# A change to a kernel

A Trainium2 kernel in Tile. Each change is traced through the code before it is run; then its result is given, and at the end why.

## The inputs

From the reference program:

~~~python
D_MODEL = 1024
BATCH = 1
SEQ = 256
DEPTH = 2
CHUNK = 64
D_FF = 2816
CONV_W = D_MODEL
CONV_K = 3
CONV_GROUPS = 16
POOL_W = D_MODEL
POOL_WINDOWS = (2, 4, 8, 16)
POOL_GROUPS = len(POOL_WINDOWS)
POOL_GC = POOL_W // POOL_GROUPS
N_BRANCH = 2
IN_COLS = 3 * CONV_W + POOL_W + N_BRANCH * D_MODEL
EPS = 1e-6
kernel_name = "hybrid_conv_pool_gated_macaron"
_drawn_inputs = setup_inputs
def setup_inputs(seed: int = 0) -> dict:
    key = jax.random.key(seed)
    ks = jax.random.split(key, 24)
    f32 = jnp.float32
    def nrm(k, shape, fan_in):
        return jax.random.normal(k, shape, f32) * (fan_in ** -0.5)
    def gain(k, shape):
        return 1.0 + 0.05 * jax.random.normal(k, shape, f32)
    L = DEPTH
    return {
        "x": jax.random.normal(ks[0], (BATCH, SEQ, D_MODEL), f32),
        "ffn1_pre": gain(ks[1], (L, D_MODEL)),
        "ffn1_post": gain(ks[2], (L, D_MODEL)),
        "ffn1_w_gate_up": nrm(ks[3], (L, D_MODEL, 2 * D_FF), D_MODEL),
        "ffn1_w_down": nrm(ks[4], (L, D_FF, D_MODEL), D_FF),
        "mix_pre": gain(ks[5], (L, D_MODEL)),
        "mix_post": gain(ks[6], (L, D_MODEL)),
        "w_in": nrm(ks[7], (L, D_MODEL, IN_COLS), D_MODEL),
        "b_gate": 0.01 * jax.random.normal(ks[8], (L, N_BRANCH * D_MODEL), f32),
        "conv_w": nrm(ks[9], (L, CONV_K, CONV_W), CONV_K),
        "w_conv_out": nrm(ks[10], (L, CONV_W, D_MODEL), CONV_W),
        "w_pool_group": nrm(ks[11], (L, POOL_GROUPS, POOL_GC, POOL_GC), POOL_GC),
        "b_pool_group": 0.01 * jax.random.normal(ks[12], (L, POOL_GROUPS, POOL_GC), f32),
        "pool_scale": gain(ks[13], (L, POOL_W)),
        "w_pool_out": nrm(ks[14], (L, POOL_W, D_MODEL), POOL_W),
        "w_o": nrm(ks[15], (L, D_MODEL, D_MODEL), D_MODEL),
        "ffn2_pre": gain(ks[16], (L, D_MODEL)),
        "ffn2_post": gain(ks[17], (L, D_MODEL)),
        "ffn2_w_gate_up": nrm(ks[18], (L, D_MODEL, 2 * D_FF), D_MODEL),
        "ffn2_w_down": nrm(ks[19], (L, D_FF, D_MODEL), D_FF),
    }
def setup_inputs(seed=0):
    import zlib
    import numpy as np
    out = dict(_drawn_inputs(seed))
    spreads = {}
    factors = {'b_gate': 8.0, 'b_pool_group': 7.442}
    for name, (base, spread) in spreads.items():
        noise = np.random.default_rng([zlib.crc32(name.encode()), seed]).standard_normal(out[name].shape)
        drawn = base * np.exp(spread * noise) if base else spread * noise
        out[name] = __import__('jax').numpy.asarray(drawn.astype(out[name].dtype))
    for name, factor in factors.items():
        out[name] = (out[name] * factor).astype(out[name].dtype)
    return out
~~~

## The kernel

This version passes the check below.

~~~python
from contextlib import ExitStack
import numpy as np
import concourse.bass as bass
import concourse.tile as tile
from concourse import mybir
from concourse._compat import with_exitstack
from concourse.masks import make_identity
F32 = mybir.dt.float32
F32R = mybir.dt.float32r
BF16 = mybir.dt.bfloat16
AF = mybir.ActivationFunctionType
ALU = mybir.AluOpType
P = 128
T = 256
D = 1024
DFF = 2816
DEPTH = 2
KT = D // P
NB = T // P
CC = 256
CHUNK = KT * CC
NFU = DFF // CC
WINDOWS = (2, 4, 8, 16)
PAD = 16
EPS = 1e-6
LOOK = 4
NFILL = 3
TAIL = 3
TURN1 = (5, 6)
WARM = 13
TURN0 = (8, 10)
F_BG, F_CW, F_PB, F_PS, F_N = 0, 16, 40, 48, 56
class InOrder:
    def __init__(self, tc, engine):
        self.tc, self.engine = tc, engine
    def __getattr__(self, name):
        f = getattr(self.engine, name)
        return lambda *a, **kw: self.tc.keep_in_program_order(f(*a, **kw))
@with_exitstack
def trunk(ctx: ExitStack, tc: tile.TileContext, x, gains, feat, wgu1, wd1, win, wco, wpg, wpo, wo, wgu2, wd2, out):
    nc = tc.nc
    pe, act, dve = (InOrder(tc, e) for e in (nc.tensor, nc.scalar, nc.vector))
    const = ctx.enter_context(tc.tile_pool(name="const", bufs=1))
    raws = ctx.enter_context(tc.tile_pool(name="raws", bufs=5))
    whi = ctx.enter_context(tc.tile_pool(name="whi", bufs=LOOK + 1))
    wlo = ctx.enter_context(tc.tile_pool(name="wlo", bufs=LOOK + 1))
    acts = ctx.enter_context(tc.tile_pool(name="acts", bufs=12))
    xts = ctx.enter_context(tc.tile_pool(name="xts", bufs=1))
    gns = ctx.enter_context(tc.tile_pool(name="gns", bufs=2))
    wide = ctx.enter_context(tc.tile_pool(name="wide", bufs=1))
    tmp = ctx.enter_context(tc.tile_pool(name="tmp", bufs=2))
    small = ctx.enter_context(tc.tile_pool(name="small", bufs=4))
    psum = ctx.enter_context(tc.tile_pool(name="psum", bufs=8, space=bass.MemoryType.PSUM))
    def bank():
        return psum.tile([P, 512], F32, name="ps")
    HALF = (slice(0, 512), slice(512, 1024))
    xs = [const.tile([P, D], F32, name=f"x{b}") for b in range(NB)]
    def load_x(b):
        for h in HALF:
            nc.sync.dma_start(xs[b][:, h], x[b * P : (b + 1) * P, h])
    ident = const.tile([P, P], F32, name="ident")
    make_identity(nc, ident)
    mhalf = const.tile([P, 1], F32, name="mhalf")
    nc.gpsimd.memset(mhalf, -0.5)
    invc = const.tile([P, PAD], F32, name="invc")
    for i in range(PAD):
        nc.gpsimd.memset(invc[:, i : i + 1], 1.0 / (i + 1))
    stream = []
    for l in range(DEPTH):
        for wgu, wd in ((wgu1, wd1), (wgu2, wd2)):
            if wgu is wgu2:
                stream += [("in", l, c) for c in (16, 17, 18, 19)]
                for j in range(4):
                    stream += [("in", l, 4 + j), ("in", l, 8 + j), ("in", l, j)]
                stream += [("in", l, c) for c in (12, 13, 14, 15, 20, 21, 22, 23)]
                stream += [("pg", l, 0)]
                stream += [("co", l, j) for j in range(4)]
                stream += [("po", l, j) for j in range(4)]
                stream += [("o", l, j) for j in range(4)]
            n = 1 if wgu is wgu1 else 2
            stream += [(f"gu{n}", l, c) for c in range(2 * NFU)]
            stream += [(f"d{n}", l, c) for c in range(NFU)]
    src = {"gu1": wgu1, "d1": wd1, "gu2": wgu2, "d2": wd2, "in": win, "co": wco, "pg": wpg, "po": wpo, "o": wo}
    ready = {}
    state = {"issued": 0, "used": 0}
    def issue(now=True):
        i = state["issued"]
        state["issued"] = i + 1
        name, l, c = stream[i]
        hi = whi.tile([P, CHUNK], F32R, name="hi")
        lo = wlo.tile([P, CHUNK], F32R, name="lo")
        h = CHUNK // 2
        for s in range(2):
            sl = slice(s * h, (s + 1) * h)
            raw = raws.tile([P, h], F32, name="raw")
            nc.sync.dma_start(raw, src[name][l, c, :, sl])
            parts.append(lambda sl=sl, raw=raw: act.copy(hi[:, sl], raw))
            parts.append(
                lambda sl=sl, raw=raw: dve.tensor_tensor(lo[:, sl], raw, hi[:, sl].bitcast(F32), op=ALU.subtract)
            )
        ready[i] = (hi, lo)
        if now:
            part(4)
    parts = []
    def part(n=1):
        for _ in range(n):
            if parts:
                parts.pop(0)()
    def chunk(name, held=0):
        i = state["used"]
        assert stream[i][0] == name, (stream[i], name)
        state["used"] = i + 1
        top_up(held + 1)
        return ready.pop(i)
    def top_up(held):
        part(len(parts))
        while state["issued"] < min(state["used"] + LOOK + 1 - held, len(stream)):
            part(len(parts))
            issue(False)
    def split(dst, src_ap, between=0):
        hi, lo = dst
        act.copy(hi, src_ap)
        part(between)
        dve.tensor_tensor(lo, src_ap, hi.bitcast(F32), op=ALU.subtract)
    def feat_product(name, acts_hl):
        ps = [bank(), bank()]
        whi_, wlo_ = (t.rearrange("p (k c) -> p k c", c=CC) for t in chunk(name))
        for i in range(2):
            cs = slice(i * P, (i + 1) * P)
            for k in range(KT):
                both, ah, _ = acts_hl[k]
                pe.matmul(ps[i], whi_[:, k, cs], both, start=(k == 0), stop=False)
                pe.matmul(ps[i][:, :T], wlo_[:, k, cs], ah, start=False, stop=(k == KT - 1))
        return ps
    def add_up(ps, tag, out=None):
        t = tmp.tile([P, 2, T], F32, name=tag)
        out = t if out is None else out
        for i in range(2):
            act.copy(t[:, i, :], ps[i][:, T:])
        part()
        for i in range(2):
            dve.tensor_tensor(out[:, i, :], ps[i][:, :T], t[:, i, :], op=ALU.add)
        return out
    def token_product(o, w, acts_hl, b, ks):
        whi_, wlo_ = (t.rearrange("p (k c) -> p k c", c=CC) for t in w)
        for n, (i, w) in enumerate(((0, whi_), (1, whi_), (0, wlo_))):
            for k in ks:
                a = acts_hl[k][1 + i][:, b, :]
                pe.matmul(o, a, w[:, k, :], start=(n == 0 and k == 0), stop=(n == 2 and k == KT - 1))
    def load_gain(l, which):
        g = gns.tile([P, D], F32, name="gain")
        nc.sync.dma_start(g, gains[which, l : l + 1, :].partition_broadcast(P))
        return g
    def rstd(parts, scale):
        v0 = small.tile([P, 1], F32, name="v0")
        dve.tensor_scalar(v0, parts[0], scale / D, scale * EPS, op0=ALU.mult, op1=ALU.add)
        v1 = small.tile([P, 1], F32, name="v1")
        dve.tensor_scalar(v1, parts[1], scale / D, v0, op0=ALU.mult, op1=ALU.add)
        r = small.tile([P, 1], F32, name="r")
        nc.gpsimd.tensor_tensor(r, v1, mhalf, op=ALU.pow)
        return r
    def sumsq(src_half):
        junk = tmp.tile([P, 512], BF16, name="junk", bufs=1)
        s = small.tile([P, 1], F32, name="ss", bufs=8)
        act.activation(junk, src_half, AF.Square, accum_out=s)
        return s
    def post(b, banks, gain, scale):
        u = wide.tile([P, D], F32, name="u")
        mul = lambda s: dve.tensor_tensor(u[:, HALF[s]], banks[s], gain[:, HALF[s]], op=ALU.mult)
        ss = sumsq(banks[0])
        mul(0)
        s1 = sumsq(banks[1])
        if b:
            part()
        r = rstd([ss, s1], scale)
        mul(1)
        for s in range(2):
            dve.scalar_tensor_tensor(
                xs[b][:, HALF[s]], u[:, HALF[s]], r, xs[b][:, HALF[s]], op0=ALU.mult, op1=ALU.add
            )
        if b:
            part()
    def pre(b, gain, r=None):
        if r is None:
            r = rstd([sumsq(xs[b][:, HALF[s]]) for s in range(2)], 1.0)
        xn = wide.tile([P, D], F32, name="xn")
        for s in range(2):
            dve.scalar_tensor_tensor(
                xn[:, HALF[s]], xs[b][:, HALF[s]], r, gain[s], op0=ALU.mult, op1=ALU.mult
            )
        return xn
    def turn(b, s):
        xn, xt = state["xn"][b], state["next"][0]
        pt = bank()
        for q in range(4):
            k = 4 * s + q
            pe.transpose(pt[:, q * P : (q + 1) * P], xn[:, k * P : (k + 1) * P], ident)
        ks = slice(4 * s, 4 * s + 4)
        split((xt[:, 0, b, ks, :], xt[:, 1, b, ks, :]), pt.rearrange("p (q t) -> p q t", q=4))
    def new_xt():
        xt = xts.tile([P, 2, NB, KT, P], F32R, name="xt")
        return xt, [(xt[:, :, :, k, :], xt[:, 0, :, k, :], xt[:, 1, :, k, :]) for k in range(KT)]
    def act_slot(dtype=F32):
        return acts.tile([P, 2, 512], dtype, name="act", tag="act")
    def split_pair(src_ap):
        t = act_slot(F32R).rearrange("p i (h t) -> p i h t", h=2)
        split((t[:, :, 0, :], t[:, :, 1, :]), src_ap, 1)
        return [(t[:, i], t[:, i, 0, :], t[:, i, 1, :]) for i in range(2)]
    def out_product(name, nchunk, acts_hl, on_block):
        banks = [[bank(), bank()] for _ in range(NB)]
        last = 2 * nchunk - 1
        def step(b, h, kt, w, kk):
            ts_ = slice(b * P, (b + 1) * P)
            wh, wl = (t.rearrange("p (k c) -> p k c", c=D)[:, kk, HALF[h]] for t in w)
            _, ah, al = acts_hl[kt]
            o = banks[b][h]
            pe.matmul(o, ah[:, ts_], wh, start=(kt == 0), stop=False)
            pe.matmul(o, ah[:, ts_], wl, start=False, stop=False)
            pe.matmul(o, al[:, ts_], wh, start=False, stop=(kt == last))
        for c in range(nchunk - TAIL):
            w = chunk(name)
            for kk in range(2):
                for b in range(NB):
                    for h in range(2):
                        step(b, h, 2 * c + kk, w, kk)
        ws = []
        for h in range(2):
            for c in range(TAIL):
                if len(ws) <= c:
                    ws.append(chunk(name, c))
                for kk in range(2):
                    step(0, h, 2 * (nchunk - TAIL + c) + kk, ws[c], kk)
        on_block(0, banks[0])
        n = 0
        for cs in (range(1), range(1, TAIL)):
            for h in range(2):
                for c in cs:
                    for kk in range(2):
                        step(1, h, 2 * (nchunk - TAIL + c) + kk, ws[c], kk)
                        n += 1
                        if n in state["turn0"]:
                            turn(0, state["turn0"].index(n))
                            if n == state["turn0"][0]:
                                issue(False)
                                part(2)
        on_block(1, banks[1])
    def fill(name, n, turns, acts_hl, take):
        ws = [chunk(name, LOOK) for _ in range(n)]
        done = 0
        for b in range(NB):
            for f in range(n):
                if f % 2 == 0:
                    ps = bank()
                for ks in (range(KT // 2), range(KT // 2, KT)):
                    token_product(ps[:, f % 2 * CC : (f % 2 + 1) * CC], ws[f], acts_hl, b, ks)
                    done += 1
                    if done in turns:
                        turn(1, turns.index(done))
                        if turns[-1] == done:
                            issue()
                if f % 2 or f + 1 == n:
                    take(b, f, ps)
                if b == NB - 1:
                    top_up(n - 1 - f)
    def turn_back(tok):
        pt = bank()
        for i in range(2):
            for b in range(NB):
                pe.transpose(pt[:, i * T + b * P : i * T + (b + 1) * P], tok[:, b * CC + i * P : b * CC + (i + 1) * P], ident)
        return pt.rearrange("p (i t) -> p i t", i=2)
    def ffn(l, gu, dn, acts_hl, on_block, nfill, turns, gains_):
        slot = act_slot()
        tok = [slot[:, f, :] for f in range(2)]
        def take(b, f, p):
            t = tok[f // 2][:, b * CC : (b + 1) * CC]
            if f % 2:
                sil = tmp.tile([P, CC], F32, name="sil")
                act.activation(sil, p[:, :CC], AF.Silu)
                dve.tensor_tensor(t, p[:, CC:], sil, op=ALU.mult)
            else:
                act.activation(t, p[:, :CC], AF.Silu)
        fill(gu, nfill, turns, acts_hl, take)
        up = feat_product(gu, acts_hl)
        hs = []
        for f in range(NFU):
            if 2 * f + 1 < nfill:
                hs += split_pair(turn_back(tok[f]))
                continue
            if 2 * f < nfill:
                sil = tmp.tile([P, 2, T], F32, name="sil")
                act.copy(sil, turn_back(tok[f]))
            else:
                sil = add_up(feat_product(gu, acts_hl), "sil")
                act.activation(sil, sil, AF.Silu)
                up = feat_product(gu, acts_hl)
            h = add_up(up, "h")
            dve.tensor_tensor(h, h, sil, op=ALU.mult)
            hs += split_pair(h)
        gains_()
        out_product(dn, NFU, hs, on_block)
    def mixer(l, acts_hl, on_block, nfill, turns, gains_):
        ft = small.tile([P, F_N], F32, name="ft", bufs=1)
        nc.sync.dma_start(ft, feat[l])
        col = lambda c: ft[:, c : c + 1]
        slots = [act_slot() for _ in range(2)]
        gtok = [slots[f // 2][:, f % 2, :] for f in range(nfill)]
        def take(b, f, p):
            n = f % 2 + 1
            src_ = p[:, : n * CC].rearrange("p (i c) -> p i c", c=CC)
            act.copy(slots[f // 2][:, :n, b * CC : (b + 1) * CC], src_)
        fill("in", nfill, turns, acts_hl, take)
        def gate(z, g, first):
            for i in range(2):
                act.activation(g[:, i, :], z[:, i, :], AF.Sigmoid, bias=col(F_BG + first + i))
            return g
        def gates():
            slots = [act_slot().rearrange("p f (i t) -> p f i t", i=2) for _ in range(2)]
            return [slots[f // 2][:, f % 2] for f in range(4)]
        ga = gates()
        ps = feat_product("in", acts_hl)
        for f in range(4):
            gate(turn_back(gtok[f]) if f < nfill else add_up(ps, "h"), ga[f], 2 * f)
        ys = []
        for j in range(4):
            c_sb = add_up(feat_product("in", acts_hl), "sil")
            v = add_up(feat_product("in", acts_hl), "h")
            u = tmp.tile([P, 2, T + 2], F32, name="cu", bufs=1)
            nc.gpsimd.memset(u[:, :, 0:2], 0.0)
            dve.tensor_tensor(u[:, :, 2:], v, c_sb, op=ALU.mult)
            y = tmp.tile([P, 2, T], F32, name="h")
            for i in range(2):
                tap = lambda n: col(F_CW + n * KT + 2 * j + i)
                act.mul(y[:, i, :], u[:, i, 0:T], tap(0))
                for n in (1, 2):
                    dve.scalar_tensor_tensor(
                        y[:, i, :], u[:, i, n : n + T], tap(n), y[:, i, :], op0=ALU.mult, op1=ALU.add
                    )
            yb = add_up(feat_product("in", acts_hl), "sil")
            dve.tensor_tensor(yb, yb, y, op=ALU.mult)
            ys += split_pair(yb)
        ds_ = []
        for j, win in enumerate(WINDOWS):
            ps = feat_product("in", acts_hl)
            p = tmp.tile([P, 2, PAD + T], F32, name="pool", bufs=3)
            nc.gpsimd.memset(p[:, :, 0:PAD], 0.0)
            add_up(ps, "sil", p[:, :, PAD:])
            s, n = p, 1
            while n < win:
                s2 = tmp.tile([P, 2, PAD + T], F32, name="pool", bufs=3)
                if 2 * n < win:
                    nc.gpsimd.memset(s2[:, :, 0:PAD], 0.0)
                dve.tensor_tensor(s2[:, :, PAD:], s[:, :, PAD:], s[:, :, PAD - n : PAD + T - n], op=ALU.add)
                s, n = s2, 2 * n
            d = tmp.tile([P, 2, T], F32, name="h")
            w1 = win - 1
            for i in range(2):
                dve.tensor_tensor(d[:, i, :w1], s[:, i, PAD : PAD + w1], invc[:, :w1], op=ALU.mult)
            dve.tensor_tensor(d[:, :, :w1], d[:, :, :w1], p[:, :, PAD : PAD + w1], op=ALU.subtract)
            dve.scalar_tensor_tensor(
                d[:, :, w1:], s[:, :, PAD + w1 :], 1.0 / win, p[:, :, PAD + w1 :], op0=ALU.mult, op1=ALU.subtract
            )
            ds_ += split_pair(d)
        gp = gates()
        for f in range(4):
            gate(add_up(feat_product("in", acts_hl), "h"), gp[f], 8 + 2 * f)
        pms = []
        w = [t.rearrange("p (k c) -> p k c", c=CC) for t in chunk("pg")]
        ps = [bank().rearrange("p (i t) -> p i t", i=2) for _ in range(4)]
        for g in range(4):
            for i in range(2):
                for k in range(2):
                    for n, (a, c) in enumerate(((0, 1), (0, 2), (1, 1))):
                        wk = w[a][:, 2 * g + k, i * P : (i + 1) * P]
                        pe.matmul(ps[g][:, i, :], wk, ds_[2 * g + k][c], start=(k + n == 0), stop=(k + n == 3))
        for g in range(4):
            pm = tmp.tile([P, 2, T], F32, name="h")
            for i in range(2):
                t = 2 * g + i
                dve.tensor_scalar(pm[:, i, :], ps[g][:, i, :], col(F_PB + t), col(F_PS + t), op0=ALU.add, op1=ALU.mult)
            pms += split_pair(pm)
        for j in range(4):
            z = add_up(feat_product("co", ys), "h")
            dve.tensor_tensor(ga[j], z, ga[j], op=ALU.mult)
        merged = []
        for j in range(4):
            z = add_up(feat_product("po", pms), "h")
            dve.tensor_tensor(z, z, gp[j], op=ALU.mult)
            dve.tensor_tensor(z, z, ga[j], op=ALU.add)
            merged += split_pair(z)
        gains_()
        out_product("o", 4, merged, on_block)
    plan = []
    for l in range(DEPTH):
        plan += [("ffn", l, "gu1", "d1", 0, 1, 4.0), ("mix", l, None, None, 2, 3, 1.0), ("ffn", l, "gu2", "d2", 4, 5, 4.0)]
    idle = act_slot(BF16)[:, 0, :]
    dve.memset(idle, 0.0)
    silu = tmp.tile([P, 512], BF16, name="junk", bufs=1)
    act.activation(silu, idle, AF.Silu)
    warm = bank()
    for _ in range(WARM):
        pe.matmul(warm, idle[:, :P], idle, start=True, stop=True)
    load_x(0)
    g = load_gain(0, 0)
    g0 = [g[:, h] for h in HALF]
    load_x(1)
    issue(False)
    state["next"] = new_xt()
    state["xn"] = [pre(0, g0), None]
    r = rstd([sumsq(xs[1][:, h]) for h in HALF], 1.0)
    turn(0, 0)
    part()
    turn(0, 1)
    part()
    state["xn"][1] = pre(1, g0, r)
    part(2)
    for n, (kind, l, gu, dn, ipre, ipost, scale) in enumerate(plan):
        acts_hl = state["next"][1]
        final = n == len(plan) - 1
        state["turn0"] = () if final else TURN0
        nxt = {}
        def gains_(l=l, ipost=ipost, final=final, n=n, nxt=nxt):
            nxt["post"] = load_gain(l, ipost)
            if not final:
                g = load_gain(plan[n + 1][1], plan[n + 1][4])
                nxt["pre"] = [g[:, h] for h in HALF]
        def on_block(b, banks, scale=scale, final=final, nxt=nxt):
            if not final and b == 0:
                state["next"] = new_xt()
            post(b, banks, nxt["post"], scale)
            if final:
                for s in range(2):
                    nc.sync.dma_start(out[b * P : (b + 1) * P, HALF[s]], xs[b][:, HALF[s]])
            else:
                state["xn"][b] = pre(b, nxt["pre"])
        nfill, turns = (1, (1, 2)) if n == 0 else (NFILL, TURN1)
        if kind == "ffn":
            ffn(l, gu, dn, acts_hl, on_block, nfill, turns, gains_)
        else:
            mixer(l, acts_hl, on_block, nfill, turns, gains_)
_OUT = (1, T, D)
def _cols(w):
    l, k, n = w.shape
    w = w.reshape(l, KT, P, n // CC, CC).transpose(0, 3, 2, 1, 4)
    return np.ascontiguousarray(w).reshape(l, n // CC, P, CHUNK)
def _rows(w):
    l, k, n = w.shape
    w = w.reshape(l, k // (2 * P), 2, P, n).transpose(0, 1, 3, 2, 4)
    return np.ascontiguousarray(w).reshape(l, k // (2 * P), P, CHUNK)
def _gate_up(w):
    c = _cols(w)
    l = c.shape[0]
    c = c.reshape(l, 2, NFU, P, CHUNK).transpose(0, 2, 1, 3, 4)
    return np.ascontiguousarray(c).reshape(l, 2 * NFU, P, CHUNK)
def kernel(**inputs):
    import concourse.bacc as bacc
    from concourse.bass_utils import run_bass_kernel_spmd
    a = {k: np.asarray(v) for k, v in inputs.items()}
    feat = lambda v: v.reshape(DEPTH, -1, P).transpose(0, 2, 1)
    pg = a["w_pool_group"].reshape(DEPTH, 4, 2, P, CC).transpose(0, 3, 1, 2, 4)
    arrays = {
        "x": np.ascontiguousarray(a["x"].reshape(T, D)),
        "gains": np.stack([a[k] for k in ("ffn1_pre", "ffn1_post", "mix_pre", "mix_post", "ffn2_pre", "ffn2_post")]),
        "feat": np.ascontiguousarray(
            np.concatenate([feat(a[k]) for k in ("b_gate", "conv_w", "b_pool_group", "pool_scale")], axis=2)
        ),
        "wgu1": _gate_up(a["ffn1_w_gate_up"]),
        "wd1": _rows(a["ffn1_w_down"]),
        "win": _cols(a["w_in"]),
        "wco": _cols(a["w_conv_out"]),
        "wpg": np.ascontiguousarray(pg).reshape(DEPTH, 1, P, CHUNK),
        "wpo": _cols(a["w_pool_out"]),
        "wo": _rows(a["w_o"]),
        "wgu2": _gate_up(a["ffn2_w_gate_up"]),
        "wd2": _rows(a["ffn2_w_down"]),
    }
    nc = bacc.Bacc("TRN2", target_bir_lowering=False, num_devices=1)
    args = [nc.dram_tensor(f"in_{k}", v.shape, mybir.dt.from_np(v.dtype), kind="ExternalInput").ap() for k, v in arrays.items()]
    out = nc.dram_tensor("out_y", (T, D), F32, kind="ExternalOutput").ap()
    with tile.TileContext(nc) as tc:
        trunk(tc, *args, out)
    r = run_bass_kernel_spmd(nc, [{f"in_{k}": v for k, v in arrays.items()}], core_ids=[0])
    return r.results[0]["out_y"].reshape(_OUT)
~~~

## The check

Each version is built for the chip and then run in the instruction-level simulator with its race detector on. The run must end, and the outputs must be finite and agree with the reference within bounds. A version can fail by a data race, a semaphore race, a deadlock, NaN or inf, wrong values, a read of memory that it has not written, or a refusal by the build. The simulator fills memory that was never written with NaN and refuses most reads of bytes that still belong to an earlier tile. Tile gives a tile its slot at its first write; tiles of one tag take their slots in the order in which the code first writes them, while other ready work may be reordered; a deadlock over slots is found when the kernel is built.

## Change 1, to the kernel above

~~~diff
--- before.py
+++ after.py
@@ -25,10 +25,10 @@
 EPS = 1e-6
 LOOK = 4
 NFILL = 3
-TAIL = 3
+TAIL = 4
 TURN1 = (5, 6)
 WARM = 13
-TURN0 = (8, 10)
+TURN0 = (10, 12)
 F_BG, F_CW, F_PB, F_PS, F_N = 0, 16, 40, 48, 56
 class InOrder:
     def __init__(self, tc, engine):
~~~

### Trace

1. The hunk changes three things. `TAIL = 3` becomes 4, which touches the chunks held in `ws` (pools `whi`/`wlo`, `bufs=LOOK + 1` = 5), the chunk range of the head loop, and the `kt` indices. `TURN0` goes from (8, 10) to (10, 12), which moves the two `turn(0, ..)` calls and the extra `issue(False)` inside block 1's matmuls. No shape, semaphore or pool size changes.

2. Head and tail indices. For `d1`, `nchunk` = 11, so the head covers c = 0..6 and the tail kt = 14..21. For `o`, `nchunk - TAIL` = 0: no head, tail kt = 0..7. Does each bank still start its group? `start=(kt == 0)` is reached at c=0, kk=0 for each b and h, and `stop` falls at kt = 7. Each `o` bank has its own 2 KiB tile, and its first matmul clears its bits, which the Trainium skill's PSUM page requires. This closes.

3. The step count of block 1. `range(1)` gives 2·1·2 = 4 steps, and `range(1, 4)` gives 2·3·2 = 12, so n runs to 16. Both 10 and 12 are reached, so both transposed halves are made. In the final phase `turn0` is (), so nothing is indexed there.

4. Slots during the tail. Let the first tail chunk be u. At c=0, `used` = u+1 and `top_up(1)` allows `issued` = u+5. At c=3, `used` = u+4 and `top_up(4)` allows u+4+5-4 = u+5. Live chunks are u..u+4, five for five slots. Chunk u+4 takes the slot of u-1, whose matmuls were emitted earlier. This closes.

5. The extra issue at n=10. `issue(False)` raises `issued` to u+6; chunk u+5 takes the slot of u. Are readers of u left? Block 1 finishes c=0 at n=4, so none remain. Its four parts go out by `part(2)` and the two `if b: part()` lines in `post(1)`. No cycle arises.

6. The next phase's `fill`, with `NFILL` = 3. Its first chunk is v = u+4. Under TAIL 3 the first was u+3, so u+3, u+4 and u+5 had all been issued. Now `issued` is u+6 = v+2, so only v and v+1 exist, while `ws = [chunk(name, LOOK) for _ in range(n)]` takes three.

7. The three calls by hand. `chunk` calls `top_up(5)`, whose limit is `used + LOOK + 1 - 5` = `used`.
   First: used v+1, issued v+2, nothing issued.
   Second: used v+2, issued v+2, nothing issued.
   Third: used v+3, issued v+2, so the loop runs `part(len(parts))` on an empty list and then `issue(False)`. That makes `hi`, `lo` and two raw DMAs, and appends four lambdas to `parts`. The loop ends and `ready.pop(v+2)` returns tiles whose writes have not been emitted.

8. Are those parts emitted before the first read? After the list is built, b=0, f=0 and f=1 run `token_product` on `ws[0]` and `ws[1]`; neither contains a `part`. `take` at f=1 has only act and dve work in the mixer and in `ffn`. `top_up` is under `if b == NB - 1`, so it does not run for b=0. At f=2, `token_product(..., ws[2], ...)` emits matmuls reading `whi_` and `wlo_` for k = 0..3. `turn(1, 0)` comes after that, and its `split` uses `between=0`. The second half, k = 4..7, also precedes `turn(1, 1)` and `issue()`, whose `part(len)` effect starts only then.

9. Could the dependency tracker still order the write first? The `act.copy(hi[:, sl], raw)` and the subtraction are created after the matmuls, so they form write-after-read edges. The matmuls have no writer to wait for. The tile gets its slot at its first write, which lies after those reads.

10. Is the place really reached? The first phase uses `nfill` = 1 with one issued chunk from the prologue and `part()` calls before it, so it is sound. The end of the first `ffn` leads to `fill("in", 3, ...)` of the mixer at l=0, with exactly the counts of step 7. Every later phase repeats it.

11. Remaining places. After done=6, `issue()` runs with `issued` = v+3 and brings it to v+4, the same as before the change. The `xt` slot is first written at n=10, after all reads of the old one. Both are sound.

12. Ranking: the certain fault is the read of the third fill chunk's `hi`/`lo` before any write is emitted, on every schedule. No slot cycle or arithmetic fault precedes it. The build may object to a tile read before it has a slot, but the nature of the fault is a read of unwritten memory, which is the forecast.

Verdict before the run: it reads memory that it has not written, or goes out of bounds (chance of passing: 3 in 100).

### Result

The version read memory that it had not written, or went out of bounds.

~~~text
RuntimeError: Attempt to read data for sbuf tensor hi_1835 (id: 243) accessed memory that's potentially conflicting with
  - hi_1534 (line 90, id: 187)
~~~

## Trying a fix

Steps 6 to 9 found this fault. `hi_1835` is the tile read with no write emitted; its bytes still belong to `hi_1534`, likely chunk u+1's `hi`, five chunks earlier. `TAIL = 4` leaves the next `fill` one chunk short, so block 1 must issue one more.

~~~diff
--- before.py
+++ after.py
@@ -241,7 +241,6 @@
                         if n in state["turn0"]:
                             turn(0, state["turn0"].index(n))
-                            if n == state["turn0"][0]:
-                                issue(False)
-                                part(2)
+                            issue(False)
+                            part(2)
         on_block(1, banks[1])
     def fill(name, n, turns, acts_hl, take):
~~~

Issuing at n=10 and n=12 brings `issued` to v+3. Chunk u+6 takes the slot of u+1, whose last reads are n=11 and n=12. Of eight parts, four go by `part(2)`, two in `post(1)`, and the rest in the first `chunk` of `fill`. Four new raws fit five buffers. The risk is an unseen wait in the in-order queues around `post(1)`; every awaited matmul precedes it, so this weighs little. Chance of passing: 93 in 100.

The patched version passed the check.

The run confirms that issuing at both n = 10 and n = 12 cures the fault; the patched version was not run on a chip. `TAIL = 4` and `TURN0 = (10, 12)` stay. "block 1 must issue one more" is too strong: draining `parts` in `fill` after the list would also put the writes first. `chunk` itself still returns a tile it has just issued undrained, should a count fall short again.

## Why change 1 failed

The deciding rule is that Tile tracks dependencies through the accesses already emitted: a reader emitted before its writer gets no wait on it.

With `TAIL = 3` the third fill chunk had already been issued at n = 8 of block 1, and its parts were emitted by the `part(2)` there and by the two `part()` calls of `post` for b = 1.

A chip would likely multiply by the weights left in the slot; this was not run.

The trace in hindsight. Steps 6 to 8 decided it: `issued` = v+2 at the start of `fill`, a third `chunk` call that issues without emitting parts, and matmuls for f = 2 ahead of any drain.

Step 1 says that the hunk changes three things, but it changes two constants, `TAIL` and `TURN0`. Step 8 has one false phrase: "`issue()`, whose `part(len)` effect starts only then". `issue()` calls `part(4)`, which pops the four queued lambdas of chunk v+2 and leaves the four of v+3. The finding stands, since the matmuls come earlier either way.

The result settles step 12's doubt: the build did not refuse the early read, and the simulator stopped at bytes of an earlier tile. In the patched version `fill` starts with `issued` = v+3, so its three `chunk` calls issue nothing.

To carry over. When a constant shifts how many chunks are prefetched across a phase boundary, recount `issued` against the chunks the next phase takes at once, and check that queued conversions are emitted before the tile's first read.
